# A change to a kernel

A Trainium2 kernel in raw Bass. Each change is traced through the code before it is run; then its result is given, and at the end why.

## The inputs

From the reference program:

~~~python
D_MODEL = 1024
BATCH = 1
SEQ = 1024
DEPTH = 2
N_MIXERS = 2
N_ATTN_LAYERS = (DEPTH + 1) // 2
N_POOL_LAYERS = DEPTH // 2
N_HEADS = 8
HEAD_DIM = D_MODEL // (2 * N_HEADS)
V_DIM = 2 * HEAD_DIM
QK_WIDTH = 2 * N_HEADS * HEAD_DIM
ROT_DIM = HEAD_DIM // 4
ROPE_THETA = 500000.0
Q_BLOCK = 128
SUBLN_EPS = 1e-5
POOL_WINDOWS = (2, 4, 8, 16)
N_POOL_GROUPS = len(POOL_WINDOWS)
POOL_GROUP_DIM = D_MODEL // N_POOL_GROUPS
N_GROUPS = 4
EXPERTS_PER_GROUP = 8
N_EXPERTS = N_GROUPS * EXPERTS_PER_GROUP
TOP_K = 2
D_EXPERT = D_MODEL // 2
MOE_BLOCK = 128
ROUTER_BIAS_SCALE = 0.01
DEEPNORM_ALPHA = (2 * DEPTH) ** 0.25
DEEPNORM_BETA = (8 * DEPTH) ** -0.25
LN_EPS = 1e-5
CHUNK = 64
EPS = 1e-6
ROPE_THETA_2 = 10000.0
RET_HEADS = 4
RET_HEAD_DIM = 64
RET_WIDTH = RET_HEADS * RET_HEAD_DIM
MLA_HEADS = 8
MLA_NOPE = 64
MLA_ROPE = 32
MLA_V = 64
MLA_WIDTH = MLA_HEADS * MLA_V
MLA_Q_RANK = 256
MLA_KV_RANK = 128
GLA_HEADS = 4
GLA_DK = 32
GLA_DV = 64
GLA_KWIDTH = GLA_HEADS * GLA_DK
def setup_inputs(seed=0):
    out = dict(first_inputs(seed))
    for name, value in second_inputs(seed + 1).items():
        if name != "x":
            out[name + "_2"] = value
    return out
def setup_inputs(seed=0):
    import zlib
    import numpy as np
    out = dict(_drawn_inputs(seed))
    spreads = {}
    factors = {'attn_lk1': 3.566,
     'attn_lq2': 4.2,
     'attn_sub_g': 4.379,
     'pool_scale': 6.112,
     'moe_b_grp_router': 6.973,
     'moe_b_exp_router': 5.045,
     'norm_w_2': 6.9,
     'ada_b_2': 2.87,
     'mla_q_norm_2': 8.0,
     'w_uq_2': 2.723,
     'mla_kv_norm_2': 8.0,
     'gla_b_g2_2': 8.0,
     'gla_norm_2': 8.0,
     'final_norm_2': 2.874}
    for name, (base, spread) in spreads.items():
        noise = np.random.default_rng([zlib.crc32(name.encode()), seed]).standard_normal(out[name].shape)
        drawn = base * np.exp(spread * noise) if base else spread * noise
        out[name] = jnp.asarray(drawn.astype(out[name].dtype))
    for name, factor in factors.items():
        out[name] = (out[name] * factor).astype(out[name].dtype)
    return out
~~~

## The kernel

This version passes the check below. Parts that the changes do not touch are left out, as marked.

~~~python
import math
from contextlib import ExitStack
import numpy as np
import concourse.bass as bass
from concourse import mybir
F32 = mybir.dt.float32
F32R = mybir.dt.float32r
I32 = mybir.dt.int32
F16 = mybir.dt.float16
ALU = mybir.AluOpType
ACT = mybir.ActivationFunctionType
AX = mybir.AxisListType
P = 128
# ... lines 14 to 17 left out
HALF = 512
# ... lines 19 to 29 left out
GROUPS, PER_GROUP = 4, 8
EXPERTS = GROUPS * PER_GROUP
DE = D // 2
# ... lines 33 to 37 left out
RH, RD = 4, 64
# ... lines 39 to 41 left out
GH, GDK, GDV, GRANK = 4, 32, 64, 16
CH = 64
# ... lines 44 to 52 left out
def constant_parts():
# ... lines 54 to 71 left out
    scale = RD ** -0.5
# ... lines 73 to 107 left out
    def sb(self, name, shape, dt=F32):
        return lined(self.nc, self.stack, f"{self.name}_{name}", shape, dt, self.name[:3] in ("qkv", "exp"))
    def ps(self, name, shape):
        return self.stack.enter_context(self.nc.psum_tensor(f"{self.name}_{name}", shape, F32))
    def sem(self, name):
        oldest = min(self.nc.free_semaphores, key=lambda n: (CLEARED.get(n, -1), n))
        s = self.nc.alloc_semaphore(f"{self.name}_{name}", num=oldest)
        self.sems.append(s)
        return s
# ... lines 117 to 121 left out
class Chain:
    def __init__(self, eng, sem, base=0):
        self.eng, self.sem, self.base, self.n = eng, sem, base, 0
    def __call__(self, ins):
        self.n += 1
        ins.then_inc(self.sem, 1)
        return ins
    def wait(self):
        self.eng.wait_ge(self.sem, self.base + self.n)
# ... lines 131 to 137 left out
        self.K, self.positions, self.tabs = K, positions, tabs
# ... lines 139 to 143 left out
        self.p_in, self.own, self.r_ready, self.t_ready, self.t_stored = (
            ph.sem(n) for n in ("p_in", "ang_own", "rest_ready", "tabs_ready", "tabs_stored"))
# ... lines 146 to 153 left out
        ch = Chain(dve, self.own)
# ... lines 155 to 207 left out
    def __init__(self, ph, out_rows, weights, gain=None):
# ... lines 209 to 225 left out
def split_product(nc, acc, a, b, start=True, stop=True):
    n = len(a[0])
    for k in range(n):
        nc.tensor.matmul(acc, a[0][k], b[0][k], start=(start and k == 0), stop=False)
        nc.tensor.matmul(acc, a[0][k], b[1][k], start=False, stop=False)
        last = nc.tensor.matmul(acc, a[1][k], b[0][k], start=False, stop=(stop and k == n - 1))
    return last
def keep_warm(nc, K, bank, n):
    for _ in range(n):
        nc.tensor.matmul(bank, K["ident"], K["warm"], start=True, stop=True)
def phase_qkv(nc, K, x, w_qkv, qkv, early, y=None, positions=None, tabs=None):
    SLOTS = 4
    HH = HALF // HD
    with Phase(nc, "qkv") as ph:
# ... lines 240 to 247 left out
        acc = ph.ps("acc", [P, SLOTS, HALF])
# ... lines 249 to 265 left out
        with nc.Block() as block:
            @block.sync
            def _(sp):
# ... lines 269 to 304 left out
                def chunk(s, load=True):
                    for t in range(TILES):
                        if y is not None:
                            sp.dma_start(y[bass.ds((s - 1) * TILES * P + t * P, P), :], zero[:, :]).then_inc(zeroed, 16)
                        store(s, t, (row_done, TILES * s + t + 1))
                        if load and t >= TILES // 2:
                            for k in (2 * t - TILES, 2 * t - TILES + 1):
                                load_raw(s + 2, k)
# ... lines 313 to 331 left out
            def _(pe):
# ... lines 333 to 337 left out
                            last = nc.tensor.transpose(tp[:, b, k, :], xin[:, i % 2, (4 * b + k) * P:(4 * b + k + 1) * P], K["ident"])
                        last.then_inc(tp_ready, 1)
                def chunk(s, u):
                    first = isinstance(s, int) and s == 0
                    if not first:
                        pe.wait_ge(w_lo, KC * s + KC)
                    for t in range(TILES):
                        if first:
                            if t > 0 and t + 1 < TILES:
                                transposes(t + 1)
                            pe.wait_ge(x_lo, 2 * t + 4)
                        pe.wait_ge(acc_done, TILES * s + t + 1)
                        cols = slice(t * P, (t + 1) * P)
                        for k in range(KC):
                            if first and t == 0:
                                pe.wait_ge(w_lo, k + 1)
                                if k == KC - 2:
                                    transposes(1)
                            last = split_product(nc, acc[:, t % SLOTS, :], [[p_[:, k, cols]] for p_ in (xh, xl)],
                                                 [[p_[:, u, k, :]] for p_ in (wh, wl)], start=(k == 0), stop=(k == KC - 1))
                        last.then_inc(acc_ready, 1)
                        if final(s) and 1 <= t <= 4:
                            early.turn(nc, pe, K, tp[:, (t - 1) % 2], t - 1)
# ... lines 361 to 365 left out
            def _(act):
# ... lines 367 to 376 left out
                def chunk(s, u):
                    first = isinstance(s, int) and s == 0
                    for t in range(TILES):
                        if first and t + 1 < TILES:
                            x_his(t + 1)
                        act.wait_ge(acc_ready, TILES * s + (t + 1))
                        act.wait_ge(stored[t % SLOTS], 16 * (TILES // SLOTS * s + t // SLOTS) + 16)
                        act.copy(row[:, t % SLOTS, :], acc[:, t % SLOTS, :]).then_inc(acc_done, 1)
                        if final(s) and 1 <= t <= 2:
                            early.copy_k(act, tp[:, t - 1], t - 1)
                        if t < TILES // 2 and not (isinstance(s, int) and s == NCHUNK - 1):
                            for k in (2 * t, 2 * t + 1):
                                w_his(s + 1, 1 - u, k)
# ... lines 390 to 397 left out
            def _(dve):
# ... lines 399 to 407 left out
                def chunk(s, u):
                    rotated = not (isinstance(s, int) and s in (0, NCHUNK - 1))
                    for t in range(TILES):
                        if isinstance(s, int) and s == 0 and t + 1 < TILES:
                            x_los(t + 1)
                        if not (isinstance(s, int) and s == NCHUNK - 1):
                            dve.wait_ge(acc_done, TILES * s + t + 1 + SLOTS)
                        if rotated:
                            ch = Chain(dve, rope, 5 * (TILES * (s - 1) + t))
                            g = row[:, t % SLOTS, :].rearrange("p (h d) -> p h d", d=HD)
                            r1, r2 = g[:, :, 0:ROT // 2], g[:, :, ROT // 2:ROT]
                            cos, sin = (K[n].rearrange("p (t c) -> p t c", t=TILES)[:, t:t + 1, :].to_broadcast([P, HH, ROT // 2])
                                        for n in ("rcos", "rsin"))
                            if t:
                                ch.wait()
                            ch(dve.tensor_tensor(t1[:, 0], r1, cos, ALU.mult))
                            ch(dve.tensor_tensor(t1[:, 1], r2, sin, ALU.mult))
                            ch(dve.tensor_tensor(t1[:, 2], r1, sin, ALU.mult))
                            ch(dve.tensor_tensor(t1[:, 3], r2, cos, ALU.mult))
                            ch.wait()
                            ch(dve.tensor_tensor(r1, t1[:, 0], t1[:, 1], ALU.subtract))
                            dve.tensor_tensor(r2, t1[:, 2], t1[:, 3], ALU.add).then_inc(row_done, 1)
                            dve.wait_ge(row_done, TILES * s + t + 1)
                        elif isinstance(s, int) and s == 0:
                            dve.sem_inc(row_done, 1)
                        if t < TILES // 2 and not (isinstance(s, int) and s == NCHUNK - 1):
                            for k in (2 * t, 2 * t + 1):
                                w_los(s + 1, 1 - u, k)
# ... lines 436 to 445 left out
    def __init__(self, nc, name, q, k, dq, scale, place=None):
        super().__init__(nc, name)
        self.q, self.k, self.dq, self.scale, self.place = q, k, dq, scale, place
# ... lines 449 to 454 left out
        self.k_in, self.q_in, self.turned, self.k_copied, self.q_copied = (
            self.sem(n) for n in ("k_in", "q_in", "turned", "k_copied", "q_copied"))
# ... lines 457 to 468 left out
            last = nc.tensor.transpose(bank[0:self.dq, t, :], src[:, 4 * (n % 2) + t, :], K["ident"])
# ... lines 470 to 477 left out
def phase_attention(nc, K, name, q, k, v, out, maps, dk, dv, mask, scale, totals, early, lam_parts=None, prefetch=None, out_rows=None):
    PAIRS = TILES // 2
    N = HEADS * PAIRS
    EXPS = 2 * maps
# ... lines 482 to 493 left out
    def turned(n):
        j, h = (n + 5) % 4, (n + 5) // 4
        return ("k", "k", "q", "q")[j], j % 2, h
    with Phase(nc, name) as ph:
# ... lines 498 to 502 left out
        bias = ph.sb("bias", [P, 2, EXPS])
# ... lines 504 to 532 left out
        with nc.Block() as block:
# ... lines 534 to 577 left out
                        last = nc.tensor.transpose(tp[0:piece.shape[-1], at, n, :], piece, K["ident"])
# ... lines 579 to 707 left out
            def _(act):
# ... lines 709 to 715 left out
                def exp(n, part, mp):
                    act.wait_ge(bias_ready, BIASES * n + (part * maps + 1 if part else mp + 1))
                    h, t = n // PAIRS, tiles_of(n)[part]
                    act.activation(prob_of(n, part, mp), scores_of(n, part, mp), ACT.Exp,
                                   bias=bias[:, n % 2, part * maps + mp:part * maps + mp + 1], scale=1.0,
# ... lines 721 to 866 left out
    K, at = {}, 0
    for name, a in parts.items():
        K[name] = held[:, at:at + a.shape[1]]
# ... lines 870 to 898 left out
def phase_out_norm(nc, K, name, mix, out_rows, h_in, g, b, w_gr, b_gr, w_er, b_er, h_out, logits, weights,
                   totals=None, sub_g=None):
    NL = GROUPS + EXPERTS
    heads = totals is not None
    T = TILES
    with Phase(nc, name) as ph:
# ... lines 905 to 916 left out
        acc = ph.ps("acc", [P, 2, HALF])
        lg = ph.ps("lg", [P, 1, HALF])
        small_in, res_in, xp_ready, x_hi, x_lo, hp_ready, hT_ready, acc_ready, r_ready = (ph.sem(n) for n in (
            "small_in", "res_in", "xp_ready", "x_hi", "x_lo", "hp_ready", "hT_ready", "acc_ready", "r_ready"))
        ms_ready, rstd_ready, h_ready, lg_ready, lg_done, stored, own = (ph.sem(n) for n in (
# ... lines 922 to 975 left out
                            last = nc.tensor.transpose(xp[:, bnk, k, :], xin[:, i % 2, (4 * bnk + k) * P:(4 * bnk + k + 1) * P], K["ident"])
# ... lines 977 to 983 left out
                            last = nc.tensor.transpose(hp[:, bnk, k, :], hn[:, (4 * bnk + k) * P:(4 * bnk + k + 1) * P], K["ident"])
# ... lines 985 to 1159 left out
def phase_route(nc, K, name, logits, gates, dest_i, tok_i, row_i, first_i, blk_i, pairs_i):
    T, E = TILES, EXPERTS
    NL = GROUPS + E
    with Phase(nc, name) as ph:
# ... lines 1164 to 1172 left out
        M = ph.sb("M", [P, T + 1, E], F16)
        before, iota_h = ph.sb("before_h", [P, P], F16), ph.sb("iota_h", [P, P], F16)
# ... lines 1175 to 1179 left out
        nov, cum, ob, obe, zero, over = (t2(n, E) for n in ("nov", "cum", "ob", "obe", "zero", "over"))
# ... lines 1181 to 1185 left out
        spare = ph.ps("spare", [P, HALF])
        halves_set, own, m_ready, ranked, exp_in, exp_out, ab_ready, tok_ready, over_ready, over_row = (ph.sem(n) for n in (
            "halves_set", "own", "m_ready", "ranked", "exp_in", "exp_out", "ab_ready", "tok_ready", "over_ready", "over_row"))
        with nc.Block() as block:
# ... lines 1190 to 1215 left out
                nc.tensor.matmul(po[0:1, :], bexp[:, 0:1], K["ident"][:, 0:OVER + 2], start=True, stop=True).then_inc(over_row, 1)
            @block.vector
            def _(dve):
# ... lines 1219 to 1239 left out
                gl, el = logits[:, :, 0:GROUPS], logits[:, :, GROUPS:NL]
# ... lines 1241 to 1336 left out
def phase_experts(nc, K, name, h, weights, tok_i, row_i, first_i, blk_i, pairs_i, y, prefetch=None):
# ... lines 1338 to 1340 left out
    with Phase(nc, name) as ph:
# ... lines 1342 to 1345 left out
        sg, hh = ph.sb("sg", [P, DE]), ph.sb("hh", [P, DE])
# ... lines 1347 to 1365 left out
        with nc.Block() as block:
# ... lines 1367 to 1428 left out
            def _(pe):
# ... lines 1430 to 1436 left out
                            last = nc.tensor.transpose(tp[:, bnk, k, :], xg[:, u, (4 * bnk + k) * P:(4 * bnk + k + 1) * P], K["ident"])
# ... lines 1438 to 1450 left out
                        last = nc.tensor.transpose(hp[:, k, :], hh[:, k * P:(k + 1) * P], K["ident"])
# ... lines 1452 to 1459 left out
                spare = tp[:, 0, :, :].rearrange("p a b -> p (a b)")
# ... lines 1461 to 1591 left out
        self.small_in = self.sem("small_in")
# ... lines 1593 to 1602 left out
class Combine:
    YB = 3
    def __init__(self, ph, K, ahead, y, gates, dest_i, out, yin, r, hn, banks, diagonals):
        self.K, self.y, self.gates, self.dest_i, self.out = K, y, gates, dest_i, out
        self.ahead, self.gb, self.hin, self.small_in, self.h_in = ahead, ahead.gb, ahead.hin, ahead.small_in, ahead.h_in
# ... lines 1608 to 1612 left out
        (self.idx_ready, self.diag_ready, self.rp_ready, self.r_taken, self.ms_ready, self.rstd_ready,
         self.h_ready, self.own) = (ph.sem(f"cb_{n}") for n in (
# ... lines 1615 to 1687 left out
class Modulation:
# ... lines 1689 to 1693 left out
        self.acc = ph.sb("ada_sum", [P, 3 * D])
# ... lines 1695 to 1699 left out
        self.bias = [self.vecs[:, KC + l * self.MK:KC + (l + 1) * self.MK] for l in range(2)]
# ... lines 1701 to 1716 left out
    def turn_vectors(self, nc, pe, K, bank):
        pe.wait_ge(self.vec_in, 16 * 5)
        nc.tensor.transpose(bank[:, 0:P], self.vec_rows[:, :], K["ident"]).then_inc(self.vec_ready, 1)
    def take_vectors(self, act, bank):
        act.wait_ge(self.vec_ready, 1)
        act.copy(self.vecs[:, :], bank[:, 0:P]).then_inc(self.vec_copied, 1)
# ... lines 1723 to 1729 left out
    def add(self, dve, n):
# ... lines 1731 to 1736 left out
        if k == 0:
# ... lines 1738 to 1740 left out
            dve.tensor_scalar(self.acc[:, :], w, c, None, ALU.mult).then_inc(self.added, 1)
        else:
            dve.scalar_tensor_tensor(self.acc[:, :], w, c, self.acc[:, :], ALU.mult, ALU.add).then_inc(self.added, 1)
# ... lines 1744 to 1751 left out
    def take(self, act, l, bank):
        act.wait_ge(self.m_ready, l + 1)
        act.copy(self.cols[:, l, :], bank[:, 0:self.MK]).then_inc(self.m_taken, 1)
    def finish(self, pool, l):
        ch = Chain(pool, self.own, 2 * l)
# ... lines 1757 to 1761 left out
        scale = cols[:, KC:2 * KC]
        ch(pool.tensor_scalar(scale, scale, 1.0, None, ALU.add))
        ch.wait()
        pool.tensor_tensor(scale, scale, self.nw[l], ALU.mult).then_inc(self.m_done, 1)
    def turn_back(self, nc, pe, K, l, bank):
        pe.wait_ge(self.m_done, l + 1)
        nc.tensor.transpose(bank[0:self.MK, P:2 * P], self.cols[:, l, :], K["ident"]).then_inc(self.mr_ready, 1)
    def take_rows(self, act, l, bank):
        act.wait_ge(self.mr_ready, l + 1)
        act.copy(self.out_rows[:, l, :], bank[0:self.MK, P:2 * P]).then_inc(self.mr_copied, 1)
# ... lines 1772 to 1776 left out
def phase_combine_pool(nc, K, ahead, y, gates, dest_i, out, w_in, w_grp, ls, counts, mix, modulation, out_rows):
# ... lines 1778 to 1780 left out
    with Phase(nc, "pool") as ph:
# ... lines 1782 to 1793 left out
        w_in_s, small_in, tp_ready, tp_copied, u_ready, u_copied, p_ready, y_ready, y_done, stored, own, padded = (
            ph.sem(n) for n in ("w_in", "small_in", "tp_ready", "tp_copied", "u_ready", "u_copied", "p_ready",
# ... lines 1796 to 1805 left out
        with nc.Block() as block:
# ... lines 1807 to 1817 left out
            def _(sp):
# ... lines 1819 to 1829 left out
                for g in range(NG):
                    sp.dma_start(wg[:, g, :, :], w_grp[g].rearrange("(k p) n -> p k n", p=P)).then_inc(small_in, 16)
                sp.dma_start(lsb[:, :], ls.partition_broadcast(P)).then_inc(small_in, 16)
                for g in range(NG):
                    sp.dma_start(inv_count[:, g, :], counts[:, g * SEQ:g * SEQ + PADW].partition_broadcast(P)).then_inc(small_in, 16)
# ... lines 1835 to 1854 left out
            def _(pe):
# ... lines 1856 to 1860 left out
                            last = nc.tensor.transpose(tp[:, b, k, :], hn[:, i % 2, (4 * b + k) * P:(4 * b + k + 1) * P], K["ident"])
# ... lines 1862 to 1873 left out
                def outputs(g):
                    pe.wait_ge(p_ready, CG * (g + 1))
                    if g == 0:
                        pe.wait_ge(small_in, 16 * (2 * NG + 1))
# ... lines 1878 to 1913 left out
            def _(act):
# ... lines 1915 to 1920 left out
                for i in range(TILES):
                    for b in range(2):
                        act.wait_ge(tp_ready, 2 * i + b + 1)
                        act.copy(hT[:, 4 * b:4 * b + 4, i * P:(i + 1) * P], tp[:, b, :, :]).then_inc(tp_copied, 1)
                    if i == TILES - 2:
                        act.wait_ge(padded, 1)
                        act.wait_ge(u_ready, 1)
                        act.copy(u[:, PADW:PADW + HALF], up[:, 0, :]).then_inc(u_copied, 1)
                for ct in range(KC):
                    if ct > 0:
                        act.wait_ge(p_ready, ct)
                    for c in range(2):
                        if ct + c > 0:
                            act.wait_ge(u_ready, 2 * ct + c + 1)
                            act.copy(u[:, PADW + c * HALF:PADW + (c + 1) * HALF], up[:, c, :]).then_inc(u_copied, 1)
# ... lines 1936 to 1942 left out
            def _(dve):
# ... lines 1944 to 1950 left out
                dve.wait_ge(cb.small_in, 32)
# ... lines 1952 to 1956 left out
                def window(ct):
# ... lines 1958 to 1970 left out
                    dve.tensor_tensor(pT[:, ct % CG, 0:PADW], edge[:, :], u[:, PADW:2 * PADW], ALU.subtract).then_inc(p_ready, 1)
# ... lines 1972 to 1982 left out
                dve.wait_ge(small_in, 16 * (2 * NG + 1))
# ... lines 1984 to 1992 left out
def phase_project(nc, K, name, x, w_in, q_norm, w_uq, kv_norm, w_ukv, mod, tabs, proj, mq, mk, mkv, head, experts=None):
# ... lines 1994 to 1997 left out
    AB, SLOTS, LAG = 3, 4, 2
    NP = len(PIECES)
    LW = MQR + MKVR
    with Phase(nc, name) as ph:
# ... lines 2002 to 2029 left out
        acc = ph.ps("acc", [P, AB, HALF])
# ... lines 2031 to 2038 left out
        (raw_in, mod_in, tab_in, small_in, x_sq, x_pow, h_ready, tp_ready, h_hi, h_lo, w_hi, w_lo, acc_ready, acc_done,
         row_done, ms_ready, lr_ready, lat_ready, lt_ready, latT_ready, lp_ready, lp_copied, mla_done,
         own, pool_own) = (ph.sem(n) for n in (
# ... lines 2042 to 2059 left out
        with nc.Block() as block:
            @block.sync
            def _(sp):
# ... lines 2063 to 2073 left out
                def load_small():
                    sp.dma_start(ln[:, 0:MQR], q_norm.partition_broadcast(P)).then_inc(small_in, 16)
                    sp.dma_start(ln[:, MQR:], kv_norm.partition_broadcast(P)).then_inc(small_in, 16)
                    sp.dma_start(wq[:, :, :], w_uq.rearrange("(k p) n -> p k n", p=P)).then_inc(small_in, 16)
                    sp.dma_start(wkv[:, :], w_ukv).then_inc(small_in, 16)
# ... lines 2079 to 2158 left out
            def _(pe):
# ... lines 2160 to 2164 left out
                            last = nc.tensor.transpose(tp[:, b, k, :], h[:, i % 2, (4 * b + k) * P:(4 * b + k + 1) * P], K["ident"])
# ... lines 2166 to 2169 left out
                        last = nc.tensor.transpose(lt[:, k, :], lat[:, j % 2, k * P:(k + 1) * P], K["ident"])
                    last.then_inc(lt_ready, 1)
                def latent_products(j):
                    pe.wait_ge(small_in, 64)
# ... lines 2174 to 2224 left out
            def _(act):
# ... lines 2226 to 2267 left out
                for s, t, n in steps:
# ... lines 2269 to 2277 left out
                    if j is not None:
                        act.wait_ge(lt_ready, j + 1)
                        act.copy(latT[:, :, :], lt[:, 0:3, :]).then_inc(latT_ready, 1)
                    act.wait_ge(acc_ready, n + 1)
                    act.wait_ge(stored[n % SLOTS], 16 * (n // SLOTS) + 16)
                    act.copy(row[:, n % SLOTS, 0:width(s)], acc[:, n % AB, 0:width(s)]).then_inc(acc_done, 1)
# ... lines 2284 to 2296 left out
            def _(dve):
# ... lines 2298 to 2367 left out
                else:
# ... lines 2369 to 2371 left out
                    dve.wait_ge(cb.small_in, 32)
# ... lines 2373 to 2387 left out
                for s, t, n in steps:
# ... lines 2389 to 2402 left out
                    if n == TILES * LATENT:
                        dve.wait_ge(tab_in, 16)
                        dve.wait_ge(small_in, 64)
# ... lines 2406 to 2423 left out
class MixAhead(Phase):
    SEGS = (("rq", "rk"), ("rz", "rz"), ("mz", "gk"), ("gg", "gz"))
# ... lines 2426 to 2431 left out
    def __enter__(self):
# ... lines 2433 to 2435 left out
        self.g2, self.bg, self.gn = self.sb("g2", [GRANK, P]), self.sb("bg", [P, 1]), self.sb("gn", [P, GDV])
# ... lines 2437 to 2439 left out
        self.small_in, self.silu_done = self.sem("small_in"), self.sem("silu_done")
        self.row_in, self.vv_in = ([self.sem(f"{n}{b}") for b in range(2)] for n in ("row_in", "vv_in"))
# ... lines 2442 to 2445 left out
    def load_row(self, sp, i):
        at = 0
        for a, b in self.SEGS:
            c0, c1 = COLS[a][0], COLS[b][1]
            sp.dma_start(self.row[:, i % 2, at:at + c1 - c0], self.proj[i * P:(i + 1) * P, c0:c1]).then_inc(self.row_in[i % 2], 16)
            at += c1 - c0
    def col(self, i, name):
        at = 0
        for a, b in self.SEGS:
            if COLS[a][0] <= COLS[name][0] < COLS[b][1]:
                at += COLS[name][0] - COLS[a][0]
                return self.row[:, i % 2, at:at + COLS[name][1] - COLS[name][0]]
            at += COLS[b][1] - COLS[a][0]
    def silus(self, act, i):
        act.wait_ge(self.row_in[i % 2], 16 * len(self.SEGS) * (i // 2 + 1))
# ... lines 2461 to 2467 left out
    def load_first(self, nc, sp):
        for n in range(2):
            self.load_w(sp, n)
        sp.dma_start(self.g2[:, :], self.w_g2).then_inc(self.small_in, 16)
        with nc.allow_non_contiguous_dma(reason="one bias per partition"):
            sp.dma_start(self.bg[:, :], self.b_g2.rearrange("o (p a) -> p (o a)", a=1)).then_inc(self.small_in, 16)
        sp.dma_start(self.gn[:, :], self.gla_norm.partition_broadcast(P)).then_inc(self.small_in, 16)
# ... lines 2475 to 2477 left out
def phase_mix_out(nc, K, name, ahead, mla_o, x, mod, final_norm, out, spare):
    T = TILES
    final = final_norm is not None
    SEGS = ahead.SEGS
    at, col_at = 0, {}
    for a, b in SEGS:
# ... lines 2484 to 2488 left out
    SMALL = 48
    scale_g = GDK ** -0.5
    raw, g2, bg, gn, row, vv = ahead.raw, ahead.g2, ahead.bg, ahead.gn, ahead.row, ahead.vv
    small_in, row_in, vv_in, raw_in = ahead.small_in, ahead.row_in, ahead.vv_in, ahead.raw_in
    with Phase(nc, name) as ph:
        w_hi, w_lo = ph.sb("w_hi", [P, KC, D], F32R), ph.sb("w_lo", [P, KC, D], F32R)
        w_hi_ready, w_lo_ready = ph.sem("w_hi_ready"), ph.sem("w_lo_ready")
        gate = ph.sb("gate", [P, D])
        mo = spare[:, 2 * D:2 * D + 2 * MH * MV].rearrange("p (u c) -> p u c", u=2)
# ... lines 2498 to 2506 stand in the diff
        a_r, a_g = ph.sb("a_r", [P, 2, RH, CH]), ph.sb("a_g", [P, GH, CH])
        past = ph.sb("past", [P, GH, CH], I32)
        s_r, s_g = ph.sb("s_r", [P, 3, 2, P]), ph.sb("s_g", [P, 3, 256])
        o, osq = ph.sb("o", [P, 8, 64]), ph.sb("osq", [P, 8, 64])
        ms, rs, half = ph.sb("ms", [P, 8]), ph.sb("rs", [P, 8]), ph.sb("half", [P, 8])
# ... lines 2512 to 2517 stand in the diff
        tA, tB, sc, pf = (ph.ps(n, [P, 4, P]) for n in ("tA", "tB", "sc", "pf"))
        u = [ph.ps(f"u{c}", [P, HALF]) for c in range(2)]
        acc = [ph.ps(f"acc{c}", [P, HALF]) for c in range(2)]
# ... lines 2521 to 2532 stand in the diff
        def has(i):
            return 0 <= i < T
        def chunk(c):
            return slice(c * CH, (c + 1) * CH)
        def small_bank(i):
            return acc[0][:, :].rearrange("p (a b) -> p a b", a=4) if i == 1 else sc
        with nc.Block() as block:
            @block.sync
            def _(sp):
                def load_row(i):
                    sp.wait_ge(t_ready, 2 * (i - 2) + 2)
                    sp.wait_ge(rkw_ready, i - 1)
# ... lines 2545 to 2557 left out
                def store(i):
                    sp.wait_ge(xn_ready, i + 1)
                    sp.dma_start(rows(out, i), xn[:, i % 2, :]).then_inc(stored[i % 2], 16)
# ... lines 2561 to 2580 left out
                for i in range(T - late, T):
                    store(i)
                for b in range(2):
                    sp.wait_ge(stored[b], 16 * (T // 2))
# ... lines 2585 to 2594 stand in the diff
                    if i >= 2:
                        pool.wait_ge(mt_ready, 2 * (i - 1))
                    pool.tensor_tensor(mixed[:, i % 2, HALF:], mo[:, i % 2, :], zs[:, i % 2, HALF:], ALU.mult).then_inc(mo_ready, 1)
                def power(i):
# ... lines 2599 to 2603 left out
                def decayed(i):
                    pool.wait_ge(t_copied, 2 * i + 1)
# ... lines 2606 to 2608 left out
                    pool.tensor_tensor(rqw[:, i % 2].rearrange("p (a b) c -> p a b c", a=2),
                                       rqm[:, i % 2].rearrange("p (a b) c -> p a b c", a=2),
                                       K["rqw"].rearrange("p (a c) -> p a c", a=2).unsqueeze(2).to_broadcast(shape),
                                       ALU.mult).then_inc(rqw_ready, 1)
                    if i >= 2:
                        pool.wait_ge(u_ready, i - 1)
                    pool.tensor_tensor(rkw[:, i % 2, :].rearrange("p (h c) -> p h c", h=RH), col(i, "rk").rearrange("p (h c) -> p h c", h=RH),
                                       K["rkw"].unsqueeze(2).to_broadcast([P, RH, RD]), ALU.mult).then_inc(rkw_ready, 1)
                def gained(i):
                    pool.wait_ge(silu_done, i + 1)
                    if i == 0:
                        pool.wait_ge(small_in, SMALL)
                    g = zs[:, i % 2, 256:HALF].rearrange("p (h c) -> p h c", h=GH)
                    pool.tensor_tensor(g, g, gn[:, :].unsqueeze(1).to_broadcast([P, GH, GDV]), ALU.mult).then_inc(zg_ready, 1)
# ... lines 2623 to 2633 left out
            def _(pe):
                Tr, M = nc.tensor.transpose, nc.tensor.matmul
                def open_tile(i):
                    pe.wait_ge(row_in[i % 2], 16 * len(SEGS) * (i // 2 + 1))
                    if i >= 3:
                        pe.wait_ge(mt_lo, 2 * (i - 3) + 2)
                    elif i > 0:
                        pe.wait_ge(t_copied, 2 * i)
                    for n in range(4):
# ... lines 2643 to 2658 stand in the diff
                                     rqm[:, i % 2, 2 * p:2 * p + 2, chunk(c)], start=True, stop=True)
                    last.then_inc(rs_ready, 1)
                def gla_scores(i):
                    pe.wait_ge(q_past, i + 1)
                    if i > 0:
                        pe.wait_ge(ag_ready, i)
                    Tr(small_bank(i)[:, 2, :], kwT[:, :], K["ident"]).then_inc(kwt_ready, 1)
                    for n, (k_, q_) in enumerate(((kneg, qpos[:, i % 2]), (kpos, qneg))):
                        if n == 1:
                            pe.wait_ge(q_ready, i + 1)
                        for c in range(2):
                            last = M(pf[chunk(c), 2 * n:2 * n + 2, :].rearrange("p a (b c) -> p (a b) c", c=CH), k_[:, chunk(c)],
                                     q_[:, :, chunk(c)], start=True, stop=True)
                    last.then_inc(gs_ready, 1)
                def updates(i):
                    pe.wait_ge(vv_in[i % 2], 32 * (i // 2) + 32)
                    pe.wait_ge(rkw_ready, i + 1)
# ... lines 2676 to 2678 left out
                    for p in range(2):
                        s = slice(p * P, (p + 1) * P)
                        for c in range(2):
                            t = chunk(c)
                            M(u[c][:, s], rkw[t, i % 2, s], vv[t, i % 2, 0, s], start=True, stop=True)
# ... lines 2684 to 2687 left out
                def outputs(i):
                    pe.wait_ge(rqw_ready, i + 1)
# ... lines 2690 to 2707 left out
                def mixed_transposes(i):
                    pe.wait_ge(mo_ready, i + 1)
                    pe.wait_ge(mix_ready, i + 1)
                    for b, bank in enumerate((tA, tB)):
                        if has(i + 2):
                            pe.wait_ge(t_copied, 2 * (i + 2) + b + 1)
                        elif i > 0:
                            pe.wait_ge(mt_lo, 2 * (i - 1) + b + 1)
                        for k in range(4):
                            last = Tr(bank[:, k, :], mixed[:, i % 2, (4 * b + k) * P:(4 * b + k + 1) * P], K["ident"])
                        last.then_inc(mt_ready, 1)
                def project(i, c, chunks=range(KC)):
# ... lines 2720 to 2724 left out
                    for n in chunks:
                        if i == 0 and c == 0:
                            pe.wait_ge(w_lo_ready, n + 1)
                        M(acc[c][:, :], mh[:, n, :], w_hi[:, n, s], start=(n == 0), stop=False)
                        M(acc[c][:, :], mh[:, n, :], w_lo[:, n, s], start=False, stop=False)
                        last = M(acc[c][:, :], ml[:, n, :], w_hi[:, n, s], start=False, stop=(n == KC - 1))
# ... lines 2731 to 2746 stand in the diff
                updates(1)
                gate_and_retention(2)
                mixed_transposes(0)
                for i in range(1, T):
                    outputs(i)
                    project(i - 1, 0)
                    if has(i + 2):
                        open_tile(i + 2)
# ... lines 2755 to 2761 left out
                    if has(i + 2):
                        gate_and_retention(i + 2)
                project(T - 1, 0)
                project(T - 1, 1)
                if not final:
# ... lines 2767 to 2789 stand in the diff
                    for b, bank in enumerate((tA, tB)):
                        act.wait_ge(mt_ready, 2 * i + b + 1)
                        part_hi(act, mh[:, 4 * b:4 * b + 4, :], bank[:, :, :]).then_inc(mt_hi, 1)
# ... lines 2793 to 2808 stand in the diff
                        act.wait_ge(mix_ready, i)
                    for c in range(2):
                        sq = act.activation(osq[chunk(c), :, :], u[c][chunk(c), :].rearrange("p (h c) -> p h c", h=8), ACT.Square)
                    sq.then_inc(sq_ready, 1)
                    for c in range(2):
                        cp = act.copy(o[chunk(c), :, :], u[c][chunk(c), :].rearrange("p (h c) -> p h c", h=8))
# ... lines 2815 to 2819 left out
                def row_sums(i):
                    act.wait_ge(x_added, 2 * i + 2)
                    if i > 0:
                        act.wait_ge(fs_ready, i)
                    act.activation(junk[:, :], xn[:, i % 2, :], ACT.Square, accum_out=fs[:, 0:1]).then_inc(sums_ready, 1)
# ... lines 2825 to 2835 stand in the diff
                take_outputs(0)
                copies(2)
                for n in range(5, KC):
                    split_hi(n)
                silus(2)
                for i in range(1, T + 2):
# ... lines 2842 to 2845 left out
                    if has(i + 1):
                        softplus(i + 1)
                    if has(i):
                        take_outputs(i)
                    if has(i + 1):
                        exponents(i + 1)
# ... lines 2852 to 2855 left out
            def _(dve):
                ch = Chain(dve, own)
                def mixed_lo(i, b):
# ... lines 2859 to 2870 stand in the diff
                                      K["decay"].rearrange("p (h c) -> p h c", h=RH), ALU.mult).then_inc(ar_ready, 1)
# ... lines 2872 to 2882 stand in the diff
                    dve.wait_ge(exps_ready, i + 1)
                    def over_heads(e):
                        return e[:, :].unsqueeze(1).to_broadcast([P, GH, P])
                    gk = gkT[:, i % 2, :]
                    ch(dve.scalar_tensor_tensor(kwT[:, :], gk, scale_g, el[:, :], ALU.mult, ALU.mult))
                    ch(dve.scalar_tensor_tensor(kneg[:, :], gk, scale_g, eneg[:, :], ALU.mult, ALU.mult))
                    dve.tensor_tensor(qpos[:, i % 2], gqm[:, i % 2], over_heads(epos), ALU.mult).then_inc(q_past, 1)
                    ch(dve.scalar_tensor_tensor(kpos[:, :], gk, scale_g, epos[:, :], ALU.mult, ALU.mult))
                    dve.tensor_tensor(qneg[:, :, :], gqm[:, i % 2], over_heads(eneg), ALU.mult).then_inc(q_ready, 1)
                def gla_parts(i):
                    dve.wait_ge(kwt_ready, i + 1)
                    dve.tensor_copy(kw[:, :], small_bank(i)[:, 2, :]).then_inc(kw_ready, 1)
# ... lines 2895 to 2897 left out
                    ch(dve.tensor_copy(a_g[:, :, :], pf[:, 2:4, :].rearrange("p a (b c) -> p (a b) c", c=CH)))
                    ch.wait()
                    settle(dve)
                    dve.copy_predicated(a_g[:, :, :], past[:, :, :], pf[:, 0:2, :].rearrange("p a (b c) -> p (a b) c", c=CH)).then_inc(ag_ready, 1)
# ... lines 2902 to 2919 left out
                def gated(i):
                    dve.wait_ge(zg_ready, i + 1)
# ... lines 2922 to 2929 left out
                def residual(i, c):
# ... lines 2931 to 2936 left out
                    dve.tensor_tensor(xn[:, i % 2, s], acc[c][:, :], gate[:, s], ALU.mult).then_inc(x_part, 1)
                    dve.wait_ge(x_part, 2 * i + c + 1)
                    dve.tensor_tensor(xn[:, i % 2, s], xn[:, i % 2, s], xr[:, s], ALU.add).then_inc(x_added, 1)
# ... lines 2940 to 2942 left out
                def final_mean(i):
                    dve.wait_ge(sums_ready, i + 1)
                    dve.tensor_scalar(fs[:, 1:2], fs[:, 0:1], 1.0 / D, RMS_EPS, ALU.mult, ALU.add).then_inc(fs_ready, 1)
# ... lines 2946 to 2966 stand in the diff
                gla_parts(1)
                mean_squares(0)
                gated(0)
# ... lines 2970 to 2973 left out
                for i in range(1, T + 2):
                    if has(i - 1):
                        mixed_lo(i - 1, 0)
                    if has(i + 1):
                        gate_in(i + 1)
                    if has(i - 1):
                        mixed_lo(i - 1, 1)
                    if has(i + 1):
                        retention_scores(i + 1)
                    if final and has(i - 2):
                        final_mean(i - 2)
                    if has(i + 1):
                        gate_sums(i + 1)
# ... lines 2987 to 3021 left out
        def moe_layer(K, l, out_rows, h_in, h_mid, prefetch, totals=None, sub_g=None):
# ... lines 3023 to 3087 left out
~~~

## The check

Each version is built for the chip and then run in the instruction-level simulator with its race detector on. The run must end, and the outputs must be finite and agree with the reference within bounds. A version can fail by a data race, a semaphore race, a deadlock, NaN or inf, wrong values, a read of memory that it has not written, or a refusal by the build. The simulator fills memory that was never written with NaN and refuses most reads of bytes that still belong to an earlier tile.

## Change 1, to the kernel above

~~~diff
--- before.py
+++ after.py
@@ -2498,9 +2498,9 @@
         rkT, rqm, rqw = ph.sb("rkT", [P, 2, 2, P]), ph.sb("rqm", [P, 2, RH, P]), ph.sb("rqw", [P, 2, RH, P])
         rkw = ph.sb("rkw", [P, 2, RH * RD])
         gkT, gqm, ggT = ph.sb("gkT", [P, 2, P]), ph.sb("gqm", [P, 2, GH, P]), ph.sb("ggT", [GRANK, 2, P])
-        z, ab, mn, sg, la, cum = (ph.sb(n, [P, P]) for n in ("z", "ab", "mn", "sg", "la", "cum"))
+        z_a, ab_a, mn_a, sg_a, la, cum_a = (ph.sb(n, [P, P]) for n in ("z", "ab", "mn", "sg", "la", "cum"))
         few, elast = ph.sb("few", [P, 8]), ph.sb("elast", [P, 2, 2])
-        last2 = few[:, 0:2]
+        last2 = [few[:, 0:2], few[:, 5:7]]
         epos, eneg, el = (ph.sb(n, [P, P]) for n in ("epos", "eneg", "el"))
         qpos, qneg = ph.sb("qpos", [P, 2, GH, P]), ph.sb("qneg", [P, GH, P])
         kneg, kpos, kwT, kw = (ph.sb(n, [P, P]) for n in ("kneg", "kpos", "kwT", "kw"))
@@ -2512,6 +2512,7 @@
         zs, silu_done, mixed = ahead.zs, ahead.silu_done, ph.sb("mixed", [P, 2, D])
         mh, ml = ph.sb("mh", [P, KC, P], F32R), ph.sb("ml", [P, KC, P], F32R)
         xr, xn = spare[:, 3 * D:4 * D], ph.sb("xn", [P, 2, D])
+        z, ab, mn, sg, cum = ([a[:, :], xn[:, 1, n * P:(n + 1) * P]] for n, a in enumerate((z_a, ab_a, mn_a, sg_a, cum_a)))
         if final:
             fn, junk = spare[:, 0:D], spare[:, D:2 * D]
             fs, fr = few[:, 2:4], few[:, 4:5]
@@ -2521,12 +2522,12 @@
         (gate_loaded, x_in, t_ready, t_copied, rs_ready, ab_ready, sg_ready, cum_ready, exps_ready, q_past, q_ready, kwt_ready,
          kw_ready, gs_ready, ar_ready, ag_ready, u_ready, s_ready, o_ready, sq_ready, o_copied, ms_ready, rms_ready, osz_ready,
          mix_ready, mo_ready, mt_ready, mt_hi, mt_lo, acc_ready, x_part, x_added, sums_ready, fs_ready, fr_ready, xn_ready,
-         rqw_ready, rkw_ready, zg_ready, set_up, own, act_own) = (ph.sem(n) for n in (
+         rqw_ready, rkw_ready, zg_ready, set_up, own, act_own, gg_turned, gg_copied, z_ready, rqm_clear) = (ph.sem(n) for n in (
             "gate_loaded", "x_in", "t_ready", "t_copied", "rs_ready", "ab_ready", "sg_ready", "cum_ready", "exps_ready",
             "q_past", "q_ready", "kwt_ready", "kw_ready", "gs_ready", "ar_ready", "ag_ready", "u_ready", "s_ready", "o_ready",
             "sq_ready", "o_copied", "ms_ready", "rms_ready", "osz_ready", "mix_ready", "mo_ready", "mt_ready", "mt_hi", "mt_lo",
             "acc_ready", "x_part", "x_added", "sums_ready", "fs_ready", "fr_ready", "xn_ready", "rqw_ready", "rkw_ready",
-            "zg_ready", "set_up", "own", "act_own"))
+            "zg_ready", "set_up", "own", "act_own", "gg_turned", "gg_copied", "z_ready", "rqm_clear"))
         mo_in, stored = ([ph.sem(f"{n}{b}") for b in range(2)] for n in ("mo_in", "stored"))
         def col(i, n):
             return row[:, i % 2, col_at[n][0]:col_at[n][1]]
@@ -2585,10 +2586,9 @@
             @block.gpsimd
             def _(pool):
                 pool.memset(half[:, :], -0.5).then_inc(set_up, 1)
-                pool.memset(rqm[:, :, :, :], 0.0).then_inc(set_up, 1)
                 pool.memset(s_r[:, 0, :, :], 0.0).then_inc(set_up, 1)
                 pool.memset(s_g[:, 0, :], 0.0).then_inc(set_up, 1)
-                pool.wait_ge(set_up, 4)
+                pool.wait_ge(set_up, 3)
                 def gated_heads(i):
                     pool.wait_ge(mo_in[i % 2], 16 * (i // 2) + 16)
                     pool.wait_ge(silu_done, i + 1)
@@ -2643,16 +2643,27 @@
                         last = Tr(tA[:, n, :], row[:, i % 2, n * P:(n + 1) * P], K["ident"])
                     last.then_inc(t_ready, 1)
                     Tr(tB[:, 0, :], col(i, "gq"), K["ident"])
-                    Tr(tB[:, 1, :], col(i, "gk"), K["ident"])
-                    Tr(tB[0:GRANK, 2, :], col(i, "gg"), K["ident"]).then_inc(t_ready, 1)
+                    last = Tr(tB[:, 1, :], col(i, "gk"), K["ident"])
+                    if i >= 2:
+                        last = Tr(tB[0:GRANK, 2, :], col(i, "gg"), K["ident"])
+                    last.then_inc(t_ready, 1)
+                def first_gates():
+                    for i in range(2):
+                        pe.wait_ge(row_in[i], 16 * len(SEGS))
+                        Tr(u[i][0:GRANK, 0:P], col(i, "gg"), K["ident"]).then_inc(gg_turned, 1)
+                    pe.wait_ge(small_in, SMALL)
+                    open_tile(0)
+                    for i in range(2):
+                        pe.wait_ge(gg_copied, i + 1)
+                        M(small_bank(i)[:, 3, :], g2[:, :], ggT[:, i, :], start=True, stop=True).then_inc(z_ready, 1)
                 def gate_and_retention(i):
-                    if i == 0:
-                        pe.wait_ge(small_in, SMALL)
-                    pe.wait_ge(t_copied, 2 * i + 2)
+                    bank = small_bank(i)
                     if i > 1:
+                        pe.wait_ge(t_copied, 2 * i + 2)
                         pe.wait_ge(kw_ready, i)
-                    bank = small_bank(i)
-                    M(bank[:, 3, :], g2[:, :], ggT[:, i % 2, :], start=True, stop=True)
+                        M(bank[:, 3, :], g2[:, :], ggT[:, i % 2, :], start=True, stop=True)
+                    else:
+                        pe.wait_ge(t_copied, 2 * i + 1)
                     for p in range(2):
                         for c in range(2):
                             last = M(bank[chunk(c), p, :].rearrange("p (h c) -> p h c", h=2), rkT[:, i % 2, p, chunk(c)],
@@ -2731,16 +2742,15 @@
                     if chunks[-1] == KC - 1:
                         last.then_inc(acc_ready, 1)
                 spare = pf[:, :, :].rearrange("p a b -> p (a b)")
-                open_tile(0)
+                first_gates()
                 keep_warm(nc, K, spare, 2)
                 gate_and_retention(0)
                 open_tile(1)
-                keep_warm(nc, K, spare, 3)
-                gate_and_retention(1)
-                keep_warm(nc, K, spare, 2)
+                keep_warm(nc, K, spare, 4)
                 gla_scores(0)
                 updates(0)
-                keep_warm(nc, K, acc[1][:, :], 5)
+                gate_and_retention(1)
+                keep_warm(nc, K, acc[1][:, :], 3)
                 gla_scores(1)
                 outputs(0)
                 open_tile(2)
@@ -2767,23 +2777,29 @@
                     keep_warm(nc, K, tA[:, :, :].rearrange("p a b -> p (a b)"), 3)
             @block.scalar
             def _(act):
-                act.wait_ge(set_up, 4)
                 def copies(i):
                     act.wait_ge(t_ready, 2 * i + 1)
                     if i >= 2:
                         act.wait_ge(rs_ready, i - 1)
                         act.wait_ge(rqw_ready, i - 1)
                         act.wait_ge(q_ready, i - 1)
+                    if i == 0:
+                        act.wait_ge(rqm_clear, 1)
                     for h in range(2):
                         r = slice(RD * h, RD * h + RD)
                         act.copy(rqm[r, i % 2, h::2, :], tA[r, 0:2, :])
                     act.copy(rkT[:, i % 2, :, :], tA[:, 2:4, :]).then_inc(t_copied, 1)
                     act.wait_ge(t_ready, 2 * i + 2)
-                    act.copy(ggT[:, i % 2, :], tB[0:GRANK, 2, :])
+                    if i >= 2:
+                        act.copy(ggT[:, i % 2, :], tB[0:GRANK, 2, :])
                     act.copy(gkT[:, i % 2, :], tB[:, 1, :])
                     for h in range(GH):
                         last = act.activation(gqm[:, i % 2, h, :], tB[:, 0, :], ACT.Copy, scale=K["ghead"][:, h:h + 1])
                     last.then_inc(t_copied, 1)
+                def copy_first_gates():
+                    for i in range(2):
+                        act.wait_ge(gg_turned, i + 1)
+                        act.copy(ggT[:, i, :], u[i][0:GRANK, 0:P]).then_inc(gg_copied, 1)
                 def mixed_his(i):
                     if i > 0:
                         act.wait_ge(acc_ready, 2 * i)
@@ -2793,16 +2809,26 @@
                 def softplus(i):
                     ch = Chain(act, act_own, i)
                     act.wait_ge(ab_ready, i + 1)
-                    ch(act.activation(ab[:, :], ab[:, :], ACT.Exp, scale=-1.0))
+                    ch(act.activation(ab[i == 1], ab[i == 1], ACT.Exp, scale=-1.0))
                     ch.wait()
-                    act.activation(sg[:, :], ab[:, :], ACT.Ln, bias=1.0).then_inc(sg_ready, 1)
+                    act.activation(sg[i == 1], ab[i == 1], ACT.Ln, bias=1.0).then_inc(sg_ready, 1)
+                def first_softplus():
+                    ch = Chain(act, act_own)
+                    for i in range(2):
+                        act.wait_ge(ab_ready, i + 1)
+                        ch(act.activation(ab[i == 1], ab[i == 1], ACT.Exp, scale=-1.0))
+                    ch.wait()
+                    for i in range(2):
+                        act.activation(sg[i == 1], ab[i == 1], ACT.Ln, bias=1.0).then_inc(sg_ready, 1)
                 def exponents(i):
                     act.wait_ge(cum_ready, i + 1)
-                    act.activation(epos[:, :], cum[:, :], ACT.Exp, scale=1.0 / 16)
-                    act.activation(eneg[:, :], cum[:, :], ACT.Exp, scale=-1.0 / 16)
+                    if i == 1:
+                        act.wait_ge(q_ready, 1)
+                    act.activation(epos[:, :], cum[i == 1], ACT.Exp, scale=1.0 / 16)
+                    act.activation(eneg[:, :], cum[i == 1], ACT.Exp, scale=-1.0 / 16)
                     for c in range(2):
-                        act.activation(el[:, chunk(c)], cum[:, chunk(c)], ACT.Exp, scale=-1.0 / 16, bias=last2[:, c:c + 1])
-                    act.activation(elast[:, i % 2, :], last2[:, :], ACT.Exp).then_inc(exps_ready, 1)
+                        act.activation(el[:, chunk(c)], cum[i == 1][:, chunk(c)], ACT.Exp, scale=-1.0 / 16, bias=last2[i == 1][:, c:c + 1])
+                    act.activation(elast[:, i % 2, :], last2[i == 1], ACT.Exp).then_inc(exps_ready, 1)
                 def take_outputs(i):
                     act.wait_ge(o_ready, i + 1)
                     if i > 0:
@@ -2825,11 +2851,11 @@
                 def split_hi(n):
                     act.wait_ge(raw_in, 16 * ahead.RAWS if n < ahead.RAWS else 16 * KC)
                     part_hi(act, w_hi[:, n, :], raw[:, n % ahead.RAWS, :]).then_inc(w_hi_ready, 1)
+                copy_first_gates()
                 copies(0)
-                softplus(0)
+                first_softplus()
+                exponents(0)
                 copies(1)
-                exponents(0)
-                softplus(1)
                 exponents(1)
                 for n in range(5):
                     split_hi(n)
@@ -2859,12 +2885,17 @@
                     dve.wait_ge(mt_hi, 2 * i + b + 1)
                     part_lo(dve, ml[:, 4 * b:4 * b + 4, :], (tA, tB)[b][:, :, :], mh[:, 4 * b:4 * b + 4, :]).then_inc(mt_lo, 1)
                 def gate_in(i):
-                    dve.wait_ge(rs_ready, i + 1)
-                    ch(dve.tensor_scalar(z[:, :], small_bank(i)[:, 3, :], bg[:, 0:1], None, ALU.add))
+                    if i < 2:
+                        dve.wait_ge(z_ready, i + 1)
+                    else:
+                        dve.wait_ge(rs_ready, i + 1)
+                    ch(dve.tensor_scalar(z[i == 1], small_bank(i)[:, 3, :], bg[:, 0:1], None, ALU.add))
                     ch.wait()
-                    dve.scalar_tensor_tensor(ab[:, :], z[:, :], -1.0, z[:, :], ALU.mult, ALU.max).then_inc(ab_ready, 1)
-                    ch(dve.tensor_scalar(mn[:, :], z[:, :], 0.0, None, ALU.min))
+                    dve.scalar_tensor_tensor(ab[i == 1], z[i == 1], -1.0, z[i == 1], ALU.mult, ALU.max).then_inc(ab_ready, 1)
+                    ch(dve.tensor_scalar(mn[i == 1], z[i == 1], 0.0, None, ALU.min))
                 def retention_scores(i):
+                    if i < 2:
+                        dve.wait_ge(rs_ready, i + 1)
                     if i >= 2:
                         dve.wait_ge(o_ready, i - 1)
                     dve.tensor_tensor(a_r[:, i % 2], small_bank(i)[:, 0:2, :].rearrange("p a (b c) -> p (a b) c", c=CH),
@@ -2872,11 +2903,11 @@
                 def gate_sums(i):
                     ch.wait()
                     dve.wait_ge(sg_ready, i + 1)
-                    ch(dve.tensor_tensor(la[:, :], mn[:, :], sg[:, :], ALU.subtract))
+                    ch(dve.tensor_tensor(la[:, :], mn[i == 1], sg[i == 1], ALU.subtract))
                     ch.wait()
-                    ch(dve.tensor_tensor_scan(cum[:, :], K["scan"], la[:, :], 0.0, ALU.mult, ALU.add))
+                    ch(dve.tensor_tensor_scan(cum[i == 1], K["scan"], la[:, :], 0.0, ALU.mult, ALU.add))
                     ch.wait()
-                    dve.tensor_scalar(last2[:, :], cum[:, CH - 1::CH], 1.0 / 16, None, ALU.mult).then_inc(cum_ready, 1)
+                    dve.tensor_scalar(last2[i == 1], cum[i == 1][:, CH - 1::CH], 1.0 / 16, None, ALU.mult).then_inc(cum_ready, 1)
                 def gla_operands(i):
                     if i >= 2:
                         dve.wait_ge(o_ready, i - 1)
@@ -2946,21 +2977,22 @@
                 def final_scale(i):
                     dve.wait_ge(fr_ready, i + 1)
                     dve.scalar_tensor_tensor(xn[:, i % 2, :], xn[:, i % 2, :], fr[:, 0:1], fn[:, :], ALU.mult, ALU.mult).then_inc(xn_ready, 1)
+                dve.memset(rqm[:, :, :, :], 0.0).then_inc(rqm_clear, 1)
                 ch(dve.tensor_copy(past[:, :, :], K["past"].unsqueeze(1).to_broadcast([P, GH, CH])))
                 ch.wait()
-                dve.wait_ge(set_up, 4)
+                dve.wait_ge(set_up, 3)
                 def split_lo(n):
                     dve.wait_ge(w_hi_ready, n + 1)
                     part_lo(dve, w_lo[:, n, :], raw[:, n % ahead.RAWS, :], w_hi[:, n, :]).then_inc(w_lo_ready, 1)
                 gate_in(0)
+                gate_in(1)
                 retention_scores(0)
                 gate_sums(0)
-                gate_in(1)
-                retention_scores(1)
+                gate_sums(1)
                 gla_operands(0)
-                gate_sums(1)
                 gla_parts(0)
                 states(0)
+                retention_scores(1)
                 gla_operands(1)
                 for n in range(4):
                     split_lo(n)
~~~

### Trace

**Step 1. The hunks in order.**
- z, ab, mn, sg, cum become two-element lists: own [P,128] buffers for index 0, and `xn[:, 1, n*P:(n+1)*P]` (columns 0 to 639) for index 1. `last2` becomes `few[:, 0:2]` and `few[:, 5:7]`.
- Four new semaphores: gg_turned, gg_copied, z_ready, rqm_clear.
- Pool loses the rqm memset, and `set_up` drops from 4 to 3.
- PE: tiles 0 and 1 turn "gg" into u[0] and u[1]. `first_gates` forms z in `small_bank(i)[:, 3, :]`. `gate_and_retention` skips z for i < 2 and waits `t_copied >= 2*i+1`. The opening order changes.
- ACT: no set_up wait; copy_first_gates, first_softplus and a q_ready wait in exponents(1) are added.
- DVE: gate_in waits z_ready for i < 2, retention_scores waits rs_ready, rqm is memset here, and the opening order changes.

**Step 2. Shapes and aliases.** `z[i == 1]` picks index 1 only for tile 1, and tiles 2 and up use index 0. `few` is 8 wide: 0:2, fs 2:4, fr 4:5, 5:7 are disjoint. xn[:, 1] holds 1024 columns and the scratch ends at 640. Could residual(1) overwrite cum[1] while ACT reads it? The reader is exponents(1), which increments exps_ready to 2. DVE's gla_operands(1) executes `dve.wait_ge(exps_ready, i + 1)` long before residual(1) on that same engine. That closes it.

**Step 3. rqm and set_up.** DVE's memset increments rqm_clear; ACT's copies(0) waits for 1 before writing rqm. copies(1) follows on ACT. PE and Pool read rqm after t_copied, so they are behind the memset too. Who orders Pool's memsets of s_r and s_g, now that ACT waits no set_up? DVE waits set_up 3 before gate_in(0). PE passes gla_scores(0), which needs q_past from DVE, before outputs(0). The Pool zeros are therefore older than PE's use of them.

**Step 4. Liveness of the opening.** PE needs row_in 64 on each buffer, then small_in 48, then open_tile(0), which for i = 0 waits row_in only. It then needs gg_copied 1 and 2, which ACT gives from gg_turned alone. gate_and_retention(0) needs t_copied 1, from ACT copies(0) (t_ready 1, rqm_clear). DVE gate_in(0) and gate_in(1) need z_ready 1 and 2. first_softplus needs ab_ready 1 and 2. retention_scores(0) needs rs_ready 1. gate_sums(0) and (1) need sg_ready 1 and 2. exponents(0) needs cum_ready 1, and gla_operands(0) needs exps_ready 1. ACT copies(1) needs t_ready 3 from open_tile(1), which needs t_copied 2. exponents(1) needs cum_ready 2 and q_ready 1, both given by DVE up to gla_operands(0). PE gla_scores(0) needs q_past 1; gate_and_retention(1) needs t_copied 3. retention_scores(1) needs rs_ready 2, after updates(0). No cycle appears in the printed lines.

**Step 5. Chains.** first_softplus adds 2 to act_own and waits for 2. softplus(2) has base 2 and waits for 3. The totals agree with the old per-tile count. On DVE, la is rewritten in gate_sums(1) only after `ch.wait()` covered the scan of gate_sums(0).

**Step 6. ggT, u and epos.** ggT[:, 0] is rewritten by copies(2) after rs_ready 1, which PE reaches after the z matmuls; matmuls complete in program order. u[0] and u[1] are read by ACT before gg_copied, and PE's next writes to u come in updates(0), after those waits. exponents(1) overwrites epos, eneg and el after `act.wait_ge(q_ready, 1)`, the last increment of gla_operands(0). These hold.

**Step 7. The sc bank, tile 0.** small_bank(0) is sc, which is [P, 4, P] fp32: 2048 bytes per partition, exactly one bank. After z_ready 1, DVE runs `dve.tensor_scalar(z[i == 1], small_bank(i)[:, 3, :], ...)`, a read of sc on all 128 partitions. What keeps PE from writing sc meanwhile? PE goes on to the z matmul of tile 1 in acc[0], two keep_warm matmuls in pf, then gate_and_retention(0). That function is printed whole for i = 0: `pe.wait_ge(t_copied, 2 * i + 1)`, then `M(bank[chunk(c), p, :]...)` into sc columns 0 to 255, over both 64-partition halves.

t_copied 1 comes from ACT's copies(0), which waits t_ready 1 and rqm_clear 1. Neither follows gate_in(0): rqm_clear is incremented by DVE's first instruction, before gate_in(0) is issued. PE waits for neither ab_ready nor any other DVE progress after the read. Before the change, z and the retention products shared rs_ready, so DVE read only after all of them.

So a PE write and a DVE read of one bank, in all four quadrants, stand unordered. The bytes differ (columns 384 to 511 against 0 to 255), but the Trainium skill's PSUM page says different addresses in the same bank and quadrant still collide, that hardware does not arbitrate, and that the guard must be by bank and quadrant.

**Step 8. Does timing hide it?** The keep_warm matmuls and the tile 1 product delay PE, so DVE may well read first when it is idle. DVE first clears 1024 fp32 per partition of rqm, copies past, and waits for Pool, so it can also arrive late. No semaphore fixes the order; a detector that works by ordering sees the pair on every run, one that needs overlap may not.

**Step 9. The other banks.** Tile 1 uses acc[0]: z is read by gate_in(1), and gate_and_retention(1) writes acc[0] after gla_scores(0), which waited q_past 1, behind gate_in(1) on DVE. That pair is ordered. gla_scores(0) writes sc column block 2 after q_past 1, behind retention_scores(0). gla_scores(1) writes acc[0] after q_past 2, behind retention_scores(1). keep_warm now fills pf only before gla_scores(0), so nobody reads pf then. Only tile 0 lacks the edge.

**Step 10. Weighing.** No deadlock, wrong alias or unwritten read was found. The one fault is the unordered sc pair: DVE's gate_in(0) read against PE's gate_and_retention(0) write, a PSUM bank conflict. Disjoint bytes leave some chance that the check does not count it, in which case the values would be right. The forecast is a race report at that pair.

Verdict before the run: it fails with a data race (chance of passing: 36 in 100).

### Result

The version failed with a data race.

~~~text
PsumBankConflict: PSUM bank conflict (core 0): PE WRITE(mixout0_sc) and the earlier DVE READ(mixout0_sc) both use PSUM bank 2, partitions 0-31, and nothing orders them: the earlier instruction is DVE instruction #2832 and engine PE is only synchronized with DVE instructions through #2830.
Prior Instruction I-19068 : DVE TensorScalarPtr wait:S[mixout0_z_ready]>=1 out=[dt.float32@mixout0_z_set:[[128, 128], [1, 128]]] in=[dt.float32@mixout0_sc_set+384:[[512, 128], [1, 128]], dt.float32@ahead0_bg_set:[[1, 128], [1, 1]]] op0=AluOpType.add reverse0=False op1=AluOpType.bypass reverse1=False apply_transpose=False is_tensor_scalar_addr=False is_scalar_tensor_tensor=False is_tensor_tensor_scan=False negate_second_output=False  update:S[mixout0_own]++1
Current Instruction I-17661 :  PE Matmult wait:S[mixout0_t_copied]>=1 out=[dt.float32@mixout0_sc_set:[[512, 64], [1, 128]]] in=[dt.float32@mixout0_rqm_set:[[1024, 128], [128, 2], [1, 64]], dt.float32@mixout0_rkT_set:[[512, 128], [1, 64]]] start_tensor_calc=True stop_tensor_calc=True tile_size=(128, 64) tile_position=(0, 0) 
~~~

## Trying a fix

Step 7 found it: PE's Matmult into mixout0_sc waits only t_copied 1, while DVE #2832, gate_in(0)'s read, is unordered beyond #2830. This repair puts gate_and_retention after that read; ab_ready, whose increment follows DVE's own-semaphore wait, supplies it.

~~~diff
--- before.py
+++ after.py
@@ -2665,4 +2665,5 @@
                     else:
                         pe.wait_ge(t_copied, 2 * i + 1)
+                        pe.wait_ge(ab_ready, i + 1)
                     for p in range(2):
                         for c in range(2):
~~~

DVE issues ab_ready 1 only after its chain wait has seen the sc read complete, so PE's retention products follow that read. The new wait closes no cycle: ab_ready 1 needs z_ready 1, set_up 3 and DVE's opening work, all given without gate_and_retention(0). For tile 1, ab_ready 2 precedes q_past 1, already waited for. The remaining risk is a later bank or buffer pair that the first report hid; the printed orders of Steps 6 and 9 make that unlikely. Chance of passing: 86 in 100.

The patched version passed the check.

The run confirms that the added wait removes the reported pair and that the new order does not deadlock; the patched version was not run on a chip. The patch cures the fault. It gives up overlap between the tile 0 retention products and `gate_in(0)`, up to `ab_ready`, one instruction past the read; the read's own increment of `own` would be a tighter point. For tile 1 the wait repeats existing order.

## Why change 1 failed

The rule, in the PSUM page and the message, goes by bank and quadrant, so a TensorE write and another engine's read of the same bank and quadrant must be ordered, even at different columns. Before the change, DVE waited rs_ready, hence for all those PE writes.

A run on a chip could go wrong if the two overlapped: the PSUM page reports an error status and wrong data for the reader. Whether they overlap in time on a chip was not measured.

The trace in hindsight. The forecast was right, and step 7 decided it. The result settles the doubt in step 8 whether this checker needs real overlap, and the one in step 10 whether disjoint columns would be excused: the message rests on an unordered pair in one bank and quadrant, at disjoint columns, and names no overlap in time. Step 9's finding that acc[0] is ordered for tile 1 holds: `gla_scores(0)` waits q_past 1, which DVE gives after `gate_in(1)`. Step 4 rested partly on left-out waits and said so with "in the printed lines"; the patched version ran to its end.

To carry over. When a change splits one producer's PSUM bank into an early result with its own semaphore and a later write by TensorE, check that the later write and the other engine's early read are ordered, either way round, by bank and quadrant, even where the columns are disjoint.
